# A change to a kernel

A Trainium2 kernel in raw Bass. Each change is traced through the code before it is run; then its result is given, and at the end why.

## The inputs

From the reference program:

~~~python
D_MODEL = 1024
BATCH = 1
SEQ = 2048
DEPTH = 1
DEC_BATCH = 8
DEC_SEQ = 1
PAST_LEN = 16384
PAGE_SIZE = 128
D_MIX = D_MODEL
W_A = D_MIX // 2
W_B = D_MIX - W_A
CHUNK = 128
H_A = 4
P_A = W_A // H_A
GROUP_B = 16
G_B = W_B // GROUP_B
N_STATE = 64
D_IN = 2 * W_A + W_B
N_EXPERTS = 16
N_EXPERT_GROUPS = 4
EXPERTS_PER_GROUP = N_EXPERTS // N_EXPERT_GROUPS
TOP_K = 2
D_FF_EXPERT = D_MODEL // 4
DEEPNORM_ALPHA = (2 * DEPTH) ** 0.25
DEEPNORM_BETA = (8 * DEPTH) ** -0.25
LN_EPS = 1e-5
DT_MIN = 1e-3
DT_MAX = 1e-1
kernel_name = "hymba_gmlp_s5_sharedrouter_moe_step"
~~~

The reference program's inputs, by name, type and shape:

~~~text
x_prompt: float32 [1, 2048, 1024]
x_sample: float32 [8, 1, 1024]
state_ssm_re: float32 [1, 8, 32, 64]
state_ssm_im: float32 [1, 8, 32, 64]
w_in: float32 [1, 1024, 1536]
w_out: float32 [1, 1024, 1024]
ln_v_g: float32 [1, 512]
ln_v_b: float32 [1, 512]
w_s: float32 [1, 4, 128, 128]
b_s: float32 [1, 4, 128]
ssm_a_re: float32 [1, 32, 64]
ssm_a_im: float32 [1, 32, 64]
ssm_log_dt: float32 [1, 32]
ssm_b_re: float32 [1, 32, 64, 16]
ssm_b_im: float32 [1, 32, 64, 16]
ssm_c_re: float32 [1, 32, 16, 64]
ssm_c_im: float32 [1, 32, 16, 64]
ssm_d: float32 [1, 32, 16]
w_glu: float32 [1, 32, 16, 16]
b_glu: float32 [1, 32, 16]
ln1_g: float32 [1, 1024]
ln1_b: float32 [1, 1024]
ln2_g: float32 [1, 1024]
ln2_b: float32 [1, 1024]
w_router: float32 [1024, 16]
router_bias: float32 [16]
w_gate: float32 [1, 16, 1024, 256]
w_up: float32 [1, 16, 1024, 256]
w_down: float32 [1, 16, 256, 1024]
~~~

## The kernel

This version passes the check below. Parts that the changes do not touch are left out, as marked.

~~~python
from contextlib import ExitStack, contextmanager
import concourse.bass as bass
from concourse import mybir
P = 128
F32 = mybir.dt.float32
I32 = mybir.dt.int32
F32R = mybir.dt.float32r
HIGH = -4096
PARTS = ((0, 0), (0, 1), (1, 0))
U32 = mybir.dt.uint32
ACT = mybir.ActivationFunctionType
ALU = mybir.AluOpType
AX = mybir.AxisListType.X
D = 1024
KD = D // P
SEQ = 2048
NS = 8
WA = 512
FT = WA // P
HA = 4
G, Q, N = 32, 16, 64
PAIRS = G // 2
L = 16
# ... lines 24 to 28 left out
CH = SEQ // P
E = 16
EG = 4
FF = 256
# ... lines 33 to 35 left out
ROUND = 12582912.0
PI_IN = 3.1415925
class Place:
    END = 229344
    def __init__(self, nc, at):
        self.nc, self.at = nc, at
    def __call__(self, name, shape, dt=F32):
        size = 4
        for n in shape[1:]:
            size *= n
        assert self.at + size <= self.END, f"{name} ends at {self.at + size}"
        tensor = self.nc.alloc_sbuf_tensor_at(name, shape, dt, offset=self.at)
        self.at += -(-size // 32) * 32
        return tensor
class Chain:
    def __init__(self, engine, sem):
        self.engine, self.sem, self.n, self.base = engine, sem, 0, None
    def value(self):
        return self.n if self.base is None else self.base + self.n
    def __call__(self, instruction):
        instruction.then_inc(self.sem, 1)
        self.n += 1
        self.engine.wait_ge(self.sem, self.value())
    def mark(self, instruction):
        instruction.then_inc(self.sem, 1)
        self.n += 1
    def settle(self):
        self.engine.wait_ge(self.sem, self.value())
    def enter(self, i, per):
        self.before, self.per = self.n, per
        self.base, self.n = i * per + self.before, 0
    def leave(self, times):
        assert self.n == self.per, f"{self.n} steps an iteration, not {self.per}"
        self.base, self.n = None, self.before + times * self.per
def hybrid_step(nc, a, o):
    ctx = ExitStack()
    with ctx, nc.allow_non_contiguous_dma(reason="small parameters are laid out by state"):
        KB = 1024
        keep = Place(nc, 17408)
        def sb(name, shape, dt=F32, where=keep):
            return where(name, shape, dt)
        held = []
        def phase_sem(name):
            held.append(nc.alloc_semaphore(name))
            return held[-1]
        def sems(names):
            return [phase_sem(n) for n in names.split()]
# ... lines 83 to 89 left out
        def dram(name, shape, dt=F32):
            return nc.dram_tensor(name, shape, dt).ap()
        u_dram = dram("u_blocks", [WA, L, K])
        us_dram = dram("u_sample", [NS, WA])
        sq_dram = dram("sq_mats", [PAIRS, P, 2, 4 * P])
        k_dram = dram("k_lags", [(L + HALF - 1) * Q, WA])
# ... lines 96 to 102 stand in the diff
        acc_dram = dram("acc_rows", [SEQ + NS + 2 * P, D])
        ident = sb("ident", [P, P])
# ... lines 105 to 108 left out
        early_at = keep.at
# ... lines 110 to 112 left out
        cb_at = keep.at
# ... lines 114 to 116 left out
        k_lag_at = keep.at
# ... lines 118 to 124 left out
        base = keep.at
# ... lines 126 to 155 left out
        with phase() as ph:
# ... lines 157 to 205 left out
            def _(sp):
# ... lines 207 to 287 left out
            def _(gp):
                gp.memset(ident[:], 0.0).then_inc(id_zero, 1)
                gp.wait_ge(id_zero, 1)
                gp.affine_select(out=ident[:], in_=ident[:], compare_op=ALU.not_equal, fill=1.0, base=0,
                                 pattern=[[-1, P]], channel_multiplier=1).then_inc(id_ready, 1)
# ... lines 293 to 304 left out
                gp.affine_select(out=d_row[:], in_=d_row[:], compare_op=ALU.is_equal, fill=0.0, base=Q - P,
                                 pattern=[[0, G], [-1, Q]], channel_multiplier=1).then_inc(d_masked, 1)
# ... lines 307 to 311 left out
                def q_pair(pair, b):
                    sh = [P, L, Q]
# ... lines 314 to 340 left out
            def _(act):
# ... lines 342 to 413 left out
                def low(c):
                    i = c // 2
                    for h in range(2):
                        part = (slice(None), i % 2, slice(4 * h, 4 * h + 4), slice(c % 2 * P, (c % 2 + 1) * P))
                        dve.wait_ge(x_hi_set, 2 * c + h + 1)
                        v.tensor_tensor(xt[1][part], tp[h][:, :].rearrange("p (k n) -> p k n", k=4),
                                        xt[0][part].bitcast(F32), ALU.subtract).then_inc(x_lo_set, 1)
# ... lines 421 to 725 left out
        with phase() as ph:
# ... lines 727 to 748 left out
            TB = K // 8
# ... lines 750 to 833 left out
                def root(c, b):
                    gp.wait_ge(var_set, c + 1)
                    gp.tensor_tensor(rs[:, b, 1:2], rs[:, b, 0:1], half_n[:], ALU.pow).then_inc(rstd_set, 1)
# ... lines 837 to 865 left out
            def _(dve):
# ... lines 867 to 903 left out
                STEPS = 4 + K.bit_length() - 1
# ... lines 905 to 923 left out
                def gate_tile(c, b):
# ... lines 925 to 927 left out
                    for h in range(HA):
                        part = v.scalar_tensor_tensor(gt[:, b % 2, h * P:(h + 1) * P], pg[b % 2][:, h, :], g_col[:, h:h + 1],
# ... lines 930 to 1032 left out
        with phase() as ph:
# ... lines 1034 to 1051 left out
            ts = sb("ts", [P, 4, PAIRS, NS], where=ps_)
# ... lines 1053 to 1072 left out
            ptr = [ph.enter_context(nc.psum_tensor(f"p_turn{i}", [P, 4, P], F32)) for i in range(2)]
# ... lines 1074 to 1191 left out
            def _(dve):
# ... lines 1193 to 1247 left out
                def carried():
# ... lines 1249 to 1254 left out
                    sh = [P, PAIRS, NS]
# ... lines 1256 to 1288 left out
            def _(pe):
# ... lines 1290 to 1304 left out
                def outputs(pair, slot, first):
# ... lines 1306 to 1315 left out
                    for r in range(2):
                        for g in range(2):
                            rows = slice(g * N, (g + 1) * N)
# ... lines 1319 to 1349 left out
                def carried_in():
                    pe.wait_ge(h0_in, 32)
                    flat = ptr[1][:, :, :].rearrange("p a b -> p (a b)")
# ... lines 1353 to 1401 left out
        TILES = CH + 1
        BIG = 1e30
        ROWS = SEQ + NS
        NT = (2 * ROWS + E * (P - 1)) // P
        GS = 4
        NT += -NT % GS
        late = Place(nc, base + 153 * KB)
        scores = sb("scores", [P, TILES, E], where=late)
        GU = 2 * KD * FF
# ... lines 1411 to 1424 stand in the diff
            z = sb("z", [P, 2, D], where=pt)
            x1 = sb("x1", [P, 2, D], where=pt)
            ax1 = sb("ax1", [P, 2, D], where=pt)
# ... lines 1428 to 1434 left out
            ag = sb("ag1", [P, 2, 2], where=pt)
            rs = sb("rs1", [P, 2, 2], where=pt)
            neg_half = sb("neg_half", [P, 1], where=pt)
# ... lines 1438 to 1444 stand in the diff
            SEL = 6
            w4, w16_, rb = (sb(n, [P, k], where=tmp_s) for n, k in (("w4", EG), ("w16r", E), ("rb", E)))
            s_bi, s_m1, s_mid = (sb(n, [P, SEL, E], where=tmp_s) for n in ("s_bi", "s_m1", "s_mid"))
            s_p6 = sb("s_p6", [P, SEL, EG, 6], where=tmp_s)
# ... lines 1449 to 1457 stand in the diff
            ptr = [ph.enter_context(nc.psum_tensor(f"p_x1t{i}", [P, 4, P], F32)) for i in range(2)]
# ... lines 1459 to 1467 stand in the diff
            wd_high, wd_low = sems("d_wd_high d_wd_low")
            FIRST_D = AUNITS + BUNITS + CUNITS + GUNITS
# ... lines 1470 to 1480 left out
            def high_of(t):
                return yb_r[:, t] if t >= 0 else cb_high[:]
# ... lines 1483 to 1488 stand in the diff
                return (y[:, bass.ds(p - 1, 1)].rearrange("p o f n -> p (o f) n") for y in (ya, yb))
            block = ph.enter_context(nc.Block())
            @block.sync
            def _(sp):
# ... lines 1493 to 1495 left out
                for dst, name in ((g1_row, "ln1_g"), (b1_row, "ln1_b")):
                    sp.dma_start(dst[:], bass.AP(tensor=a[name].tensor, offset=0, ap=[[0, P], [1, D]])).then_inc(row_in, 16)
                sp.dma_start(w_r[:, :, 0:E], a["w_router"].rearrange("(k p) e -> p k e", p=P)).then_inc(wr_in, 16)
                def rows_in(p, b):
                    sp.wait_ge(x1_set, p + 1)
                    sp.dma_start(z[:, b, :], a["x_prompt"][0, bass.ds(p * P + P, P), :]).then_inc(z_in[b], 16)
# ... lines 1502 to 1512 stand in the diff
                stores(1, 1)
                for n in range(2):
                    rows = slice(SEQ + NS + n * P, SEQ + NS + n * P + P)
                    sp.dma_start(acc_dram[rows, :], ax1[:, 1, :]).then_inc(ax1_stored[1], 16)
                def units_in(p):
                    sp.wait_ge(mix_low, p * 2 + 2)
# ... lines 1519 to 1528 left out
                for p in range(2, CH + 1):
# ... lines 1530 to 1532 left out
                    if p < CH - 1:
                        rows_in(p, p % 2)
# ... lines 1535 to 1540 stand in the diff
                    sp.wait_ge(s[0], (CH // 2 + 1) * 16)
                sp.wait_ge(x1_stored[1], CH // 2 * 16)
                sp.wait_ge(ax1_stored[1], (CH // 2 + 2) * 16)
            @block.gpsimd
            def _(gp):
                def low(c, b, n=P):
                    for h, src in enumerate(mixer(c)):
                        part = slice(h * FT, (h + 1) * FT)
                        gp.wait_ge(mix_high, c * 2 + h + 1)
                        gp.tensor_tensor(mixt[1][:, b, part, 0:n], src, mixt[0][:, b, part, 0:n].bitcast(F32),
                                         ALU.subtract).then_inc(mix_low, 1)
                def root(c, b, n=P):
                    gp.wait_ge(var_set, c + 1)
                    gp.tensor_tensor(rs[0:n, b, 1:2], rs[0:n, b, 0:1], neg_half[0:n], ALU.pow).then_inc(rstd_set, 1)
# ... lines 1555 to 1563 left out
                gp.wait_ge(sc_zero, 2)
                gp.affine_select(out=live[:], in_=live[:], compare_op=ALU.is_ge, fill=0.0, base=NS - 1,
                                 pattern=[[0, 1]], channel_multiplier=-1).then_inc(sel_set, 1)
                io = dict(allow_small_or_imprecise_dtypes=True)
                gp.dma_start(rb[:], bass.AP(tensor=a["router_bias"].tensor, offset=0, ap=[[0, P], [1, E]])).then_inc(rb_in, 16)
                gp.iota(w4[:], [[-1, EG]], base=EG, channel_multiplier=0, **io).then_inc(sel_set, 1)
                gp.iota(w16_[:], [[-1, E]], base=E, channel_multiplier=0, **io).then_inc(sel_set, 1)
# ... lines 1571 to 1577 stand in the diff
                root(0, 0, NS)
# ... lines 1579 to 1610 stand in the diff
                    if not first:
                        act.wait_ge(o_prod, c - 1)
                    for h, src in enumerate(mixer(c)):
                        nc.scalar.copy(mixt[0][:, b, h * FT:(h + 1) * FT, 0:n], src).then_inc(mix_high, 1)
# ... lines 1615 to 1673 left out
            def _(dve):
                v = nc.vector
                ch = Chain(dve, ddch)
                def select(lo, n, have, sample=False, rows=P):
                    dve.wait_ge(r_set, have)
                    tt, ts, stt, rd = v.tensor_tensor, v.tensor_scalar, v.scalar_tensor_tensor, v.tensor_reduce
# ... lines 1680 to 1683 left out
                    bi, m1, mid = s_bi[0:rows, 0:n], s_m1[0:rows, 0:n], s_mid[0:rows, 0:n]
                    p6, gs, gq = s_p6[0:rows, 0:n], s_gs[0:rows, 0:n], s_gq[0:rows, 0:n]
                    red, s1, s2 = s_red[0:rows, 0:n], s_s1[0:rows, 0:n], s_s2[0:rows, 0:n]
# ... lines 1687 to 1694 left out
                    def first_max(x, weight, mid, out, k):
                        sh = [rows, n, k]
# ... lines 1697 to 1715 left out
                    if sample:
                        ch.settle()
                        for one in (oh1, oh2):
# ... lines 1719 to 1724 stand in the diff
                    for m in range(2):
                        cols = slice(m * SUP, (m + 1) * SUP)
                        v.scalar_tensor_tensor(z[0:n, b, cols], z[0:n, b, cols], ALPHA, po[b][m][0:n, :], ALU.mult,
                                               ALU.add).then_inc(z_set, 1)
                def norm(c, b, first, half, n=P):
                    dve.wait_ge(z_set, c * 2 + 2)
# ... lines 1731 to 1752 left out
                def units(p):
# ... lines 1754 to 1756 left out
                    for u, t in STEPS_D[p]:
                        v.tensor_tensor(low_of(t), raw_of(t), high_of(t).bitcast(F32), ALU.subtract).then_inc(wd_low, 1)
                dve.wait_ge(row_in, 32)
                residual(0, 0, 0, NS)
                norm(0, 0, True, 0, NS)
                residual(1, 1, 0)
# ... lines 1763 to 1777 stand in the diff
                norm(CH, 0, False, CH // 2)
                turn(CH, 0)
                select(CH + 1 - SEL, SEL, CH + 1, True)
            @block.tensor
            def _(pe):
# ... lines 1783 to 1850 left out
                pe.wait_ge(z_set, CH * 2)
# ... lines 1852 to 1855 left out
                gather_parts(CH, False)
        with phase() as ph:
# ... lines 1858 to 1878 stand in the diff
            spare, nothing = sb("spare_e", [P, 1], where=late), sb("nothing", [P, 1], where=late)
            gi, si = sb("gi", [P, GS], U32, where=late), sb("si", [P, 2], U32, where=late)
# ... lines 1881 to 1883 left out
            sl = sb("sl", [P, 2, FF], where=pt)
            hh = sb("hh", [P, 2, FF], where=pt)
# ... lines 1886 to 1894 stand in the diff
            st2, ag2 = sb("st2", [P, TILES, 2, 6], where=rows), sb("ag2", [P, TILES, 2], where=rows)
            var2, rstd2 = sb("var2", [P, TILES], where=rows), sb("rstd2", [P, TILES], where=rows)
# ... lines 1897 to 1899 left out
            rows = Place(nc, ya_at)
# ... lines 1901 to 1907 left out
            zi_at = base + 53 * KB + 2 * GU * 4
# ... lines 1909 to 1911 left out
            zi_early = sb("zi_early", [P, EARLY, D], where=Place(nc, early_at))
            rows = Place(nc, zi_at)
# ... lines 1914 to 1920 stand in the diff
            pt_xx = ph.enter_context(nc.psum_tensor("p_xt", [P, 2, 4, P], F32))
# ... lines 1922 to 1935 stand in the diff
            added = [phase_sem(f"added{i}") for i in range(2)]
            BY_ACT = 9
# ... lines 1938 to 1956 left out
            def _(sp):
# ... lines 1958 to 1966 left out
                def raw_landed(e):
                    sp.wait_ge(gu_in[e % 2], (e // 2 + 1) * 32)
                    sp.sem_inc(raw_ready, 1)
# ... lines 1970 to 1975 stand in the diff
                    down(e)
                for e in range(2):
# ... lines 1978 to 1997 left out
                sp.wait_ge(te_set, 3)
                real = [sp.value_load(tab_r[0:1, n:n + 1], min_val=16, max_val=NT * 8) for n in range(2)]
                for n in range(2):
                    sp.wait_ge(added[n], real[n])
# ... lines 2002 to 2007 stand in the diff
                for n, c in enumerate(ORDER):
                    if KINDS[n] in "PQ":
                        sp.wait_ge(lifted, 2 * lifts(n))
# ... lines 2011 to 2016 left out
                sp.wait_ge(y_stored, TILES * 16)
            @block.gpsimd
            def _(gp):
                gp.memset(nothing[:], 0.0).then_inc(nothing_set, 1)
                gp.wait_ge(nothing_set, 1)
                def gather(i, b, first):
# ... lines 2023 to 2028 stand in the diff
                    gp.indirect_dma_start(xg[:, b, :], None, x1_dram,
                                          bass.IndirectOffsetOnAxis(ap=gi[:, b:b + 1], axis=0)).then_inc(xg_in[b], 16)
                def add(i, b, first):
                    if first:
                        gp.wait_ge(lists_set, 2)
                    else:
                        gp.wait_ge(added[b], (i - b) * 8)
                    gp.tensor_copy(si[:, b:b + 1], s_idx[:, bass.ds(i, 1)]).then_inc(si_set, 1)
                    gp.wait_ge(si_set, i + 1)
                    gp.wait_ge(yo_act, i + 1)
                    gp.wait_ge(yo_dve, i + 1)
# ... lines 2040 to 2053 stand in the diff
                for b in range(GS):
                    gather(GS + b, b, False)
                    add(b, b % 2, b < 2)
# ... lines 2057 to 2091 left out
            @block.vector
            def _(dve):
                v = nc.vector
# ... lines 2095 to 2141 stand in the diff
                ch(ts(tix[:], tix_row, float(E - 1), None, ALU.min))
                ch(ts(tab[0:1, 1, :], tix[:], 1.0, None, ALU.add))
# ... lines 2144 to 2152 stand in the diff
                for n in range(2):
                    ch(ts(tab_r[:, n:n + 1], te[:, E - 1:E], 1.0 - n, None, ALU.add))
                ch(ts(tab_r[:], tab_r[:], 1, None, ALU.logical_shift_right))
                ch(ts(tab_r[:], tab_r[:], 4, None, ALU.logical_shift_left))
                v.memset(var2[:], 1.0).then_inc(te_set, 1)
                def turn(i, b):
                    for h in range(2):
                        part = slice(h * 4, h * 4 + 4)
                        dve.wait_ge(xt_hi, i * 2 + h + 1)
                        low = tt(xl[:, b, part, :], pt_x[h], xh[:, b, part, :].bitcast(F32), ALU.subtract)
                    low.then_inc(xt_lo, 1)
                def prep(i, slot, cs):
                    for c in cs:
                        at = slice(c * QG, (c + 1) * QG)
                        dve.wait_ge(hi_set, i * 4 + 4 + c + 1)
                        low = tt(wgu[:, slot, 1, at], raw[:, slot, at], wgu[:, slot, 0, at].bitcast(F32), ALU.subtract)
                        low.then_inc(prep_done if c == 3 else low_set, 1)
                def hidden(i, b, first):
# ... lines 2171 to 2177 stand in the diff
                    tt(ht[1][:, b], pt_h[:, :, :], ht[0][:, b].bitcast(F32), ALU.subtract).then_inc(ht_set, 1)
                def result(i, b, first):
# ... lines 2180 to 2182 left out
                    v.tensor_copy(yo[:, b, SUP:D], pd[1][:, :]).then_inc(yo_dve, 1)
                def step(i, b, begun=2, last=False):
# ... lines 2185 to 2243 left out
            def _(act):
# ... lines 2245 to 2273 left out
                def step(i, b, begun=2, last=False):
# ... lines 2275 to 2292 left out
                def result(i, b, first):
                    act.wait_ge(d_prod, i + 2)
                    if not first:
                        act.wait_ge(added[b], (i - b) * 8)
# ... lines 2297 to 2308 stand in the diff
                for i in range(4):
                    step(i, i % 2, i // 2)
# ... lines 2311 to 2359 left out
            @block.tensor
            def _(pe):
# ... lines 2362 to 2388 stand in the diff
                        pe.wait_ge(xt_lo, i)
                    for k in range(KD):
# ... lines 2391 to 2429 left out
                def step(i, g, start=False, last=False):
# ... lines 2431 to 2478 left out
~~~

## The check

Each version is built for the chip and then run in the instruction-level simulator with its race detector on. The run must end, and the outputs must be finite and agree with the reference within bounds. A version can fail by a data race, a semaphore race, a deadlock, NaN or inf, wrong values, a read of memory that it has not written, or a refusal by the build. The simulator fills memory that was never written with NaN and refuses most reads of bytes that still belong to an earlier tile. The race detector takes semaphore waits and drains, with what follows from them, as order. Queue order serves between TensorE's matmuls and transposes, except in the row-tile case below; on another engine it does not order a compute instruction's write after an earlier compute instruction's read, whatever the distance. It also counts as data races, when nothing orders them, two engines on one PSUM bank and 32-partition quadrant, reads included; two matmuls from different row tiles of one tiling mode into one bank and quadrant; and two Pool instructions in which different Q7 cores both read or both write the same 16 partitions, the cores being counted from each operand's start partition. A wait on an engine's compute instruction covers its earlier compute instructions. Most reads of SBUF or PSUM bytes last written under another tensor's name are refused, padding included.

## Change 1, to the kernel above

~~~diff
--- before.py
+++ after.py
@@ -96,7 +96,8 @@
         XH = 2 * P
         NH = SEQ // XH
         xt_dram = [dram(f"x_turned_{n}", [NH, P, KD * XH]) for n in ("high", "low")]
-        x1_dram = dram("x1_rows", [SEQ + NS, D])
+        XW = D + E
+        x1_dram = dram("x1_rows", [SEQ + NS, XW])
         wd_dram = [dram(f"w_down_{n}", [E, P, 4 * SUP]) for n in ("high", "low")]
         wd_src = a["w_down"][0].rearrange("e (p k) (h f) -> e p (k h) f", p=P, h=2)
         NUNITS = 4 * E
@@ -1411,14 +1412,17 @@
         QG = GU // 4
         steady = Place(nc, mixs_at)
         i48, i128 = sb("i48", [P, NT], where=steady), sb("i128", [P, P], where=steady)
-        thr, id1, valid = (sb(n, [P, TILES], where=steady) for n in ("thr", "id1", "valid"))
+        id1, xslot = sb("id1", [P, TILES], where=steady), sb("xslot", [1, NT], where=steady)
         padrow, ones_e = sb("padrow", [P, NT], where=steady), sb("ones_e", [P, E], where=steady)
         below = sb("below", [P, P], F32R, where=steady)
         late_ones = Place(nc, base - P * 4 - 32)
         ones2, less = sb("ones2", [P, P], F32R, where=late_ones), sb("less", [2, 1], where=late_ones)
         assert late_ones.at <= base
-        reset = sb("reset", [P, E, TILES], where=steady)
-        ones_f = sb("ones_f", [P, P], where=steady)
+        CHOICES = {6: (0, 4), 10: (4, 4), 13: (8, 3)}
+        LAST = sum(n for _, n in CHOICES.values())
+        comb = sb("comb", [P, TILES, E], where=steady)
+        cum = sb("cum", [P, LAST + 1, E], F32R, where=steady)
+        ones_f = sb("ones_f", [P, P], where=Place(nc, late.at))
         assert steady.at <= mixs_at + 2 * WA * 4
         with phase() as ph:
             pt = Place(nc, base)
@@ -1438,7 +1442,8 @@
             assert pt.at <= base + 153 * KB, pt.at - base
             kept = Place(nc, k_lag_at)
             oh1, oh2 = (sb(n, [P, TILES, E], where=kept) for n in ("oh1", "oh2"))
-            msk = sb("msk", [P, TILES, E], F32R, where=kept)
+            msk = sb("msk", [P, TILES + 1, E], F32R, where=kept)
+            oh12 = sb("oh12", [P, 2, TILES, E], where=Place(nc, k_lag_at))
             gate_k = sb("gate_k", [P, 2, TILES], where=kept)
             assert kept.at <= k_lag_at + 2 * WA * 4
             tmp_s = Place(nc, us_at)
@@ -1449,9 +1454,11 @@
             s_gs, s_gq = sb("s_gs", [P, SEL, EG], where=tmp_s), sb("s_gq", [P, SEL, EG], where=tmp_s)
             s_red, s_s1, s_s2 = (sb(n, [P, SEL], where=tmp_s) for n in ("s_red", "s_s1", "s_s2"))
             live = sb("live", [P, 1], where=tmp_s)
+            part_k = sb("part_k", [P, 2, SEL, E], where=Place(nc, early_at))
+            assert 2 * SEL * E * 4 <= cb_at - early_at
             RG = P // 4
             w_r = sb("w_r", [P, KD, RG], where=tmp_s)
-            late_d = Place(nc, late.at)
+            late_d = Place(nc, late.at + P * 4)
             rq, fold = sb("rq", [P, P], where=late_d), sb("fold", [P, E], where=late_d)
             assert tmp_s.at <= base - P * 4 - 32
             po = [[ph.enter_context(nc.psum_tensor(f"p_out{i}{n}", [P, SUP], F32)) for n in range(2)] for i in range(2)]
@@ -1459,9 +1466,9 @@
             prt = ph.enter_context(nc.psum_tensor("p_router", [P, E], F32))
             prq = ph.enter_context(nc.psum_tensor("p_parts", [P, P], F32))
             (row_in, wr_in, half_set, mix_high, mix_low, o_prod, z_set, var_set, rstd_set, x1_set, ax1_set, x1_turned, x1t_act,
-             x1t_dve, r_prod, r_set, sc_zero, ddch, rb_in, sel_set, consts, wo_high, wo_low, rq_prod, rq_set, fold_set) = sems("""row1_in wr_in half_set mix_high mix_low o_prod z_set var1_set
+             x1t_dve, r_prod, r_set, sc_zero, ddch, rb_in, sel_set, consts, wo_high, wo_low, rq_prod, rq_set, fold_set, chosen, comb_set, dgch) = sems("""row1_in wr_in half_set mix_high mix_low o_prod z_set var1_set
              rstd1_set x1_set ax1_set x1_turned x1t_act x1t_dve r_prod r_set sc_zero ddch
-             rb_in sel_set consts wo_high wo_low rq_prod rq_set fold_set""")
+             rb_in sel_set consts wo_high wo_low rq_prod rq_set fold_set chosen comb_set dgch""")
             z_in = [phase_sem(f"z_in{i}") for i in range(2)]
             x1_stored = [phase_sem(f"x1_stored{i}") for i in range(2)]
             wd_ld, wd_st = ([phase_sem(f"d_wd_{k}{i}") for i in range(2)] for k in ("in", "stored"))
@@ -1483,6 +1490,14 @@
             def landed(p, of, each):
                 return sum(len(u) for q, u in STEPS_D.items() if q <= p and (q - p) % of == 0) * each
             ax1_stored = [phase_sem(f"ax1_stored{i}") for i in range(2)]
+            comb_stored = phase_sem("comb_stored")
+            def combine(gp, ch, lo, n):
+                at = slice(lo, lo + n)
+                for k, one in enumerate((oh1, oh2)):
+                    ch.mark(gp.tensor_tensor(part_k[:, k, 0:n], one[:, at, :], gate_k[:, k, at].unsqueeze(2).broadcast_to([P, n, E]), ALU.mult))
+                ch.settle()
+                by_rank = comb[:, at, :].rearrange("p t (j g) -> p t g j", g=EG)
+                return gp.tensor_tensor(by_rank, *(part_k[:, k, 0:n].rearrange("p t (g j) -> p t g j", g=EG) for k in range(2)), ALU.add)
             def mixer(p):
                 if isinstance(p, int) and p == 0:
                     return mixs_t[:, 0:FT, :], mixs_t[:, FT:KD, :]
@@ -1502,11 +1517,11 @@
                 def stores(p, b):
                     rows = bass.ds(p * P - P, P)
                     sp.wait_ge(x1_set, p + 1)
-                    sp.dma_start(x1_dram[rows, :], x1[:, b, :]).then_inc(x1_stored[b], 16)
+                    sp.dma_start(x1_dram[rows, 0:D], x1[:, b, :]).then_inc(x1_stored[b], 16)
                     sp.wait_ge(ax1_set, p + 1)
                     sp.dma_start(acc_dram[rows, :], ax1[:, b, :]).then_inc(ax1_stored[b], 16)
                 rows_in(0, 0)
-                sp.dma_start(x1_dram[SEQ:, :], x1[0:NS, 0, :]).then_inc(x1_stored[0], 16)
+                sp.dma_start(x1_dram[SEQ:, 0:D], x1[0:NS, 0, :]).then_inc(x1_stored[0], 16)
                 sp.wait_ge(ax1_set, 1)
                 sp.dma_start(acc_dram[SEQ:SEQ + NS, :], ax1[0:NS, 0, :]).then_inc(ax1_stored[0], 16)
                 rows_in(1, 1)
@@ -1535,6 +1550,12 @@
                     stores(p, p % 2)
                     if p - 2 in STEPS_D:
                         units_out(p - 2)
+                    if p - 2 in CHOICES:
+                        lo, n = CHOICES[p - 2]
+                        sp.wait_ge(comb_set, list(CHOICES).index(p - 2) + 1)
+                        sp.dma_start(x1_dram[lo * P:(lo + n) * P, D:].rearrange("(t p) e -> p t e", p=P),
+                                     comb[:, lo:lo + n, :]).then_inc(comb_stored, 16)
+                sp.wait_ge(comb_stored, len(CHOICES) * 16)
                 for b in range(2):
                     sp.wait_ge(wd_st[b], landed(CH + b, 2, 32))
                 for s in (x1_stored, ax1_stored):
@@ -1571,7 +1592,9 @@
                 for part in (oh1, oh2, gate_k):
                     gp.memset(part[:], 0.0).then_inc(sel_set, 1)
                 gp.wait_ge(sel_set, 6)
-                gp.tensor_copy(msk[:], oh1[:]).then_inc(sel_set, 1)
+                gp.tensor_copy(msk[:, 0:TILES], oh1[:]).then_inc(sel_set, 1)
+                gp.tensor_copy(msk[:, TILES:], oh1[:, 0:1]).then_inc(sel_set, 1)
+                gp.tensor_copy(cum[:, 0:1], oh1[:, 0:1]).then_inc(sel_set, 1)
                 gp.memset(neg_half[:], -0.5).then_inc(half_set, 1)
                 gp.wait_ge(half_set, 1)
                 low(2, 0)
@@ -1579,32 +1602,38 @@
                 low(3, 1)
                 root(1, 1)
                 gp.iota(i48[:], [[1, NT]], base=0, channel_multiplier=0, **io).then_inc(consts, 1)
-                gp.iota(i128[:], [[1, P]], base=0, channel_multiplier=0, **io).then_inc(consts, 1)
-                gp.iota(thr[:], [[P, TILES]], base=0, channel_multiplier=0, **io).then_inc(consts, 1)
+                gp.iota(i128[:], [[2, P]], base=1 - P, channel_multiplier=0, **io).then_inc(consts, 1)
                 gp.iota(id1[:], [[P, TILES]], base=1, channel_multiplier=1, **io).then_inc(consts, 1)
                 gp.iota(padrow[:], [[0, NT // 2], [P, 2]], base=ROWS + 1, channel_multiplier=1, **io).then_inc(consts, 1)
-                gp.memset(valid[:], 1.0).then_inc(consts, 1)
+                gp.iota(xslot[:], [[0, NT // GS], [XW, GS]], base=D, channel_multiplier=0, **io).then_inc(consts, 1)
                 gp.memset(ones_f[:], 1.0).then_inc(consts, 1)
                 gp.memset(ones_e[:], 1.0).then_inc(consts, 1)
-                gp.memset(reset[:], 1.0).then_inc(consts, 1)
+                gp.iota(less[:], [[0, 1]], base=0, channel_multiplier=-1, **io).then_inc(consts, 1)
+                gp.wait_ge(consts, 8)
+                gp.tensor_copy(ones2[:], ones_f[:]).then_inc(consts, 1)
                 gp.wait_ge(consts, 9)
-                gp.memset(reset[:, :, 0:1], 0.0).then_inc(consts, 1)
-                gp.affine_select(out=valid[:, CH:CH + 1], in_=valid[:, CH:CH + 1], compare_op=ALU.is_ge, fill=0.0,
-                                 base=NS - 1, pattern=[[0, 1]], channel_multiplier=-1).then_inc(consts, 1)
-                gp.tensor_copy(ones2[:], ones_f[:]).then_inc(consts, 1)
-                gp.iota(less[:], [[0, 1]], base=0, channel_multiplier=-1, **io).then_inc(consts, 1)
-                gp.wait_ge(consts, 13)
                 gp.affine_select(out=ones_f[:], in_=ones_f[:], compare_op=ALU.is_gt, fill=0.0, base=0,
                                  pattern=[[1, P]], channel_multiplier=-1).then_inc(consts, 1)
-                gp.wait_ge(consts, 14)
+                gp.wait_ge(consts, 10)
                 gp.tensor_copy(below[:], ones_f[:]).then_inc(consts, 1)
-                with gp.Fori(1, CH // 2 - 1) as i:
-                    for b in range(2):
-                        low(i * 2 + 2 + b, b)
-                        root(i * 2 + b, b)
+                ch = Chain(gp, dgch)
+                gp.wait_ge(sel_set, 9)
+                def count(step):
+                    lo, n = CHOICES[step]
+                    gp.wait_ge(chosen, list(CHOICES).index(step) + 1)
+                    combine(gp, ch, lo, n).then_inc(comb_set, 1)
+                    for t in range(lo, lo + n):
+                        ch(gp.tensor_tensor(cum[:, t + 1], cum[:, t].bitcast(F32), msk[:, t].bitcast(F32), ALU.add))
+                for p in range(2, CH - 2):
+                    low(p + 2, p % 2)
+                    root(p, p % 2)
+                    if p - 2 in CHOICES:
+                        count(p - 2)
                 low(CH, 0)
-                for p in range(CH - 2, CH + 1):
-                    root(p, p % 2)
+                root(CH - 2, 0)
+                root(CH - 1, 1)
+                count(CH - 3)
+                root(CH, 0)
             @block.scalar
             def _(act):
                 def high(c, b, first=False, n=P):
@@ -1719,6 +1748,7 @@
                             ch.mark(ts(one[:, CH, :], one[:, CH, :], live[:, 0:1], None, ALU.mult))
                         ch(ts(gate_k[:, :, CH], gate_k[:, :, CH], live[:, 0:1], None, ALU.mult))
                     ch(tt(ms, o1, o2, ALU.add))
+                    dve.sem_inc(chosen, 1)
                 def residual(c, b, half, n=P):
                     dve.wait_ge(z_in[b], (half + 1) * 16)
                     dve.wait_ge(o_prod, c + 1)
@@ -1763,15 +1793,16 @@
                 dve.wait_ge(wg_stored, GUNITS * 32)
                 turn(0, 0, True, NS)
                 norm(1, 1, True, 0)
-                CHOICES = {6: (0, 4), 10: (4, 4), 13: (8, 3)}
                 for c in range(2, CH):
                     residual(c, c % 2, c // 2)
                     turn(c - 1, 1 - c % 2, c == 2)
                     norm(c, c % 2, False, c // 2)
                     units(c - 2)
                     if c == 4:
-                        dve.wait_ge(sel_set, 7)
+                        dve.wait_ge(sel_set, 9)
                         dve.wait_ge(rb_in, 16)
+                        dve.wait_ge(consts, 11)
+                        ch(v.tensor_scalar(i128[:], i128[:], 0.5, None, ALU.mult))
                     if c in CHOICES:
                         select(*CHOICES[c], c - 1)
                 residual(CH, 0, CH // 2)
@@ -1858,21 +1889,18 @@
             pt = Place(nc, base)
             def tmp(name, shape, dt=F32):
                 return sb(name, shape, dt, where=pt)
-            m1, pos = tmp("m1", [P, TILES, E]), tmp("pos", [P, TILES, E])
-            tot_e, inc_e = (tmp(n, [P, E, TILES]) for n in ("tot_e", "inc_e"))
-            red = tmp("red", [P, 2, TILES])
-            rowf, tilef = (tmp(n, [P, 2, TILES]) for n in ("rowf", "tilef"))
-            posi, posj = tmp("posi", [P, 2, TILES], I32), tmp("posj", [P, 2, TILES], I32)
+            pos, mine = tmp("pos", [P, TILES, E]), tmp("mine", [P, 2, TILES, E])
+            red, rowf, tilef = (tmp(n, [P, 2, TILES]) for n in ("red", "rowf", "tilef"))
+            first = tmp("first", [P, E])
             nt, te = tmp("nt", [P, E]), tmp("te", [P, E])
             past, of_tile, tix, tsl = tmp("past", [P, E]), tmp("of_tile", [P, 2]), tmp("tix", [1, NT]), tmp("tsl", [1, NT])
             lst, pad = tmp("lst", [P, NT]), tmp("pad", [P, NT])
-            tilehot, hot = tmp("tilehot", [P, 2, TILES, 2, NT]), tmp("hot", [P, 2, TILES, NT])
+            hot = tmp("hot", [P, 2, TILES, NT], F32R)
             assert pt.at <= base + 35 * KB, pt.at - base
-            rowhot = sb("rowhot", [P, 2, TILES, P], where=Place(nc, base + 35 * KB))
-            gates = sb("gates", [P, NT], where=late)
+            rowhot = sb("rowhot", [P, 2, TILES, P], F32R, where=Place(nc, base + 35 * KB))
             g_idx, s_idx = sb("g_idx", [P, NT], U32, where=late), sb("s_idx", [P, NT], U32, where=late)
-            small = Place(nc, base + 51 * KB)
-            tab = sb("tab", [P, 5, NT], I32, where=small)
+            small = Place(nc, base + 51 * KB + 512)
+            tab = sb("tab", [P, 6, NT], I32, where=small)
             tab_r = sb("tab_r", [P, 2], I32, where=small)
             assert small.at <= base + 53 * KB
             tab_e = sb("tab_e", [P, E], I32, where=late)
@@ -1886,9 +1914,9 @@
             ht = [sb(f"ht_{n}", [P, 2, 2, P], F32R, where=pt) for n in ("high", "low")]
             assert pt.at <= base + 32 * KB
             pt = Place(nc, base + 35 * KB)
-            xg = sb("xg", [P, GS, D], where=pt)
-            assert pt.at <= base + 53 * KB
-            assert pt.at <= base + 51 * KB
+            xg = sb("xg", [P, GS, XW], where=pt)
+            xg_all = sb("xg_all", [P, GS * XW], where=Place(nc, base + 35 * KB))
+            assert pt.at <= base + 51 * KB + 512
             rows = Place(nc, base + 35 * KB)
             g2_row, b2_row = sb("g2_row", [P, D], where=rows), sb("b2_row", [P, D], where=rows)
             rows = Place(nc, base + 32 * KB)
@@ -1914,7 +1942,8 @@
             b_high, b_parts = (sb(n, [2, D], F32R, where=rows) for n in ("b_high", "b_parts"))
             diag = sb("diag", [P, 2, P], where=rows)
             assert rows.at <= zi_at + EARLY * D * 4
-            b_both = sb("b_both", [2, D], where=Place(nc, base + 47 * KB))
+            b_both = sb("b_both", [2, D], where=Place(nc, zi_at + 3 * D * 4))
+            assert rows.at <= zi_at + 3 * D * 4
             def row_of(c):
                 return zi_early[0:tokens(c), c, :] if c < EARLY else zi[0:tokens(c), c, :]
             pg = [ph.enter_context(nc.psum_tensor(f"p_gu{i}", [P, 2, FF], F32)) for i in range(2)]
@@ -1922,14 +1951,14 @@
             pt_x = [pt_xx[:, h] for h in range(2)]
             pt_h = ph.enter_context(nc.psum_tensor("p_ht", [P, 2, P], F32))
             pd = [ph.enter_context(nc.psum_tensor(f"p_d{i}", [P, SUP], F32)) for i in range(2)]
-            p_ls = ph.enter_context(nc.psum_tensor("p_list", [P, 2, NT], F32))
+            p_ls = ph.enter_context(nc.psum_tensor("p_list", [P, NT], F32))
             (nothing_set, cnt_prod, tables_set, hot_set, list_prod, lists_set, raw_ready, wd_ready, hi_set, prep_done,
              edch, gi_set, si_set, x_turned, xt_hi, xt_lo, gu_prod, silu_set, h_set, h_turned, ht_set, d_prod, yo_act,
              yo_dve, te_set, row2_in, half_set, var_set, rstd_set, g_set, centred, scaled, shifted, y_stored,
-             tile_set, tile_turned, diag_set, lift_prod, lifted, b_split, mean_set, ssq_set, fdch, spun, ht_high, low_set, id_set, row_set, ids_put, gates_put) = sems("""nothing_set cnt_prod tables_set2 hot_set list_prod
+             tile_set, tile_turned, diag_set, lift_prod, lifted, b_split, mean_set, ssq_set, fdch, spun, ht_high, low_set, row_set, comb_set, comb_in, egch) = sems("""nothing_set cnt_prod tables_set2 hot_set list_prod
              lists_set raw_ready wd_ready w_high_set prep_done edch gi_set si_set xg_turned xg_act xg_dve gu_prod silu_set hh_set h_turned
              ht_set d_prod yo_act yo_dve te_set row2_in half2_set var2_set rstd2_set g_set centred scaled shifted
-             y_stored tile_set tile_turned diag_set lift_prod lifted b_split mean_set ssq_set fdch spun ht_high w_low_set id_set row_set ids_put gates_put""")
+             y_stored tile_set tile_turned diag_set lift_prod lifted b_split mean_set ssq_set fdch spun ht_high w_low_set row_set comb_set2 comb_in egch""")
             acc_in = [phase_sem(f"acc_in{c}") for c in range(TILES)]
             gu_in = [phase_sem(f"gu_in{i}") for i in range(2)]
             wd_in = [phase_sem(f"wd_in{i}") for i in range(2)]
@@ -1970,6 +1999,9 @@
                 def down_landed(e):
                     sp.wait_ge(wd_in[e % 2], (e // 2 + 1) * 32)
                     sp.sem_inc(wd_ready, 1)
+                sp.wait_ge(comb_set, 1)
+                sp.dma_start(x1_dram[LAST * P:SEQ, D:].rearrange("(t p) e -> p t e", p=P), comb[:, LAST:CH, :]).then_inc(comb_in, 16)
+                sp.dma_start(x1_dram[SEQ:, D:], comb[0:NS, CH, :]).then_inc(comb_in, 16)
                 for e in range(2):
                     gate_up(e)
                 for e in range(2):
@@ -2002,6 +2034,7 @@
                 rows_in([c for c in ORDER if c < EARLY or c == CH])
                 sp.wait_ge(prep_done, NT)
                 sp.wait_ge(x_turned, NT)
+                sp.wait_ge(h_set, NT - 2)
                 for dst, name in ((g2_row, "ln2_g"), (b_both, "ln2_b"), (b2_row, "ln2_b")):
                     sp.dma_start(dst[:], bass.AP(tensor=a[name].tensor, offset=0, ap=[[0, dst.shape[0]], [1, D]])).then_inc(row2_in, 16)
                 rows_in([c for c in ORDER if EARLY <= c < CH])
@@ -2023,6 +2056,7 @@
                     if not first:
                         gp.wait_ge(xg_in[b], (i - b) * (16 // GS))
                         gp.wait_ge(x_turned, i - GS + 1)
+                        gp.wait_ge(h_set, i - GS + 1)
                     gp.tensor_copy(gi[:, b:b + 1], g_idx[:, bass.ds(i, 1)]).then_inc(gi_set, 1)
                     gp.wait_ge(gi_set, i + 1)
                     gp.tensor_tensor(spare[:], nothing[:], nothing[:], ALU.add)
@@ -2040,14 +2074,8 @@
                     gp.tensor_tensor(spare[:], nothing[:], nothing[:], ALU.add)
                     gp.indirect_dma_start(acc_dram, bass.IndirectOffsetOnAxis(ap=si[:, b:b + 1], axis=0),
                                           yo[:, b, :], None, compute_op=ALU.add).then_inc(added[b], 16)
-                st_ = [P, TILES, NT]
-                gp.wait_ge(id_set, 1)
-                for k in range(2):
-                    gp.wait_ge(hot_set, k + 1)
-                    gp.tensor_tensor(tilehot[:, k, :, 0, :], hot[:, k], id1[:].unsqueeze(2).broadcast_to(st_), ALU.mult).then_inc(ids_put, 1)
-                rest = [P, TILES - BY_ACT, NT]
-                gp.tensor_tensor(tilehot[:, 1, BY_ACT:, 1, :], hot[:, 1, BY_ACT:], gate_k[:, 1, BY_ACT:].unsqueeze(2).broadcast_to(rest),
-                                 ALU.mult).then_inc(ids_put, 1)
+                combine(gp, Chain(gp, egch), LAST, SEL).then_inc(comb_set, 1)
+                gp.wait_ge(comb_in, 32)
                 gp.wait_ge(lists_set, 1)
                 for b in range(GS):
                     gather(b, b, True)
@@ -2095,47 +2123,37 @@
                 ch = Chain(dve, edch)
                 tt, ts, stt, rd = v.tensor_tensor, v.tensor_scalar, v.scalar_tensor_tensor, v.tensor_reduce
                 dve.wait_ge(cnt_prod, 1)
-                cnt, pre = (pd[n][:, 0:TILES * E].rearrange("p (t g j) -> p t g j", g=EG, j=E // EG) for n in (1, 0))
-                by_rank = "p (j g) t -> p t g j"
-                ch(v.tensor_copy(tot_e[:].rearrange(by_rank, g=EG), cnt))
-                flat = "p e t -> p (e t)"
-                ch(v.tensor_tensor_scan(inc_e[:].rearrange(flat), reset[:].rearrange(flat), tot_e[:].rearrange(flat), 0.0,
-                                        ALU.mult, ALU.add))
-                by_e = [P, E, TILES]
-                ch(tt(reset[:], inc_e[:, :, TILES - 1:TILES].broadcast_to(by_e), thr[:].unsqueeze(1).broadcast_to(by_e), ALU.is_gt))
-                ch(rd(nt[:], reset[:], axis=AX, op=ALU.add))
-                ch(ts(nt[:], nt[:], 1.0, None, ALU.max))
+                pre = pd[0][:, 0:TILES * E].rearrange("p (t e) -> p t e", e=E)
+                cnt = pd[0][:, TILES * E:(TILES + 1) * E].rearrange("p (g j) -> p j g", g=EG)
+                by_rank = "p (j g) -> p j g"
+                HALF_TILE = (P - 1) / 2
+                ch(ts(nt[:].rearrange(by_rank, g=EG), cnt, HALF_TILE, 1.0 / P, ALU.add, ALU.mult))
+                ch(ts(nt[:], nt[:], ROUND, None, ALU.add))
+                ch(ts(nt[:], nt[:], -ROUND, 1.0, ALU.add, ALU.max))
                 ch(v.tensor_tensor_scan(te[:], ones_e[:], nt[:], 0.0, ALU.mult, ALU.add))
-                ts(tab_e[:], te[:], 1.0, None, ALU.add).then_inc(te_set, 1)
-                ch(tt(nt[:], te[:], nt[:], ALU.subtract))
-                ch(tt(inc_e[:], inc_e[:], tot_e[:], ALU.subtract))
-                ch(stt(inc_e[:], nt[:].unsqueeze(2).broadcast_to(by_e), float(P), inc_e[:], ALU.mult, ALU.add))
-                ch(tt(pos[:].rearrange("p t (g j) -> p t g j", g=EG), pre, inc_e[:].rearrange(by_rank, g=EG), ALU.add))
-                for k, oh in enumerate((oh1, oh2)):
-                    ch(tt(m1[:], oh[:], pos[:], ALU.mult))
-                    ch(rd(red[:, k, :], m1[:], axis=AX, op=ALU.add))
-                ch(v.tensor_copy(posi[:], red[:]))
-                ch(ts(posj[:], posi[:], P - 1, None, ALU.bitwise_and))
-                ch(v.tensor_copy(rowf[:], posj[:]))
-                ch(ts(posj[:], posi[:], 7, None, ALU.logical_shift_right))
-                ch(v.tensor_copy(tilef[:], posj[:]))
-                tt(id1[:], id1[:], valid[:], ALU.mult).then_inc(id_set, 1)
-                sh, st_ = [P, TILES, P], [P, TILES, NT]
-                dve.wait_ge(id_set, 1)
+                ch(stt(first[:].rearrange("p (g j) -> p j g", g=EG), te[:].rearrange(by_rank, g=EG), -HALF_TILE / P,
+                       nt[:].rearrange(by_rank, g=EG), ALU.add, ALU.subtract))
+                ch(stt(pos[:], first[:].unsqueeze(1).broadcast_to([P, TILES, E]), float(P), pre, ALU.mult, ALU.add))
+                ch(tt(mine[:], oh12[:], pos[:].unsqueeze(1).broadcast_to([P, 2, TILES, E]), ALU.mult))
+                ch(rd(red[:], mine[:], axis=AX, op=ALU.add))
+                ch(ts(tilef[:], red[:], 1.0 / P, ROUND, ALU.mult, ALU.add))
+                ch(ts(tilef[:], tilef[:], -ROUND, None, ALU.add))
+                ch.mark(stt(rowf[:], tilef[:], -float(P), red[:], ALU.mult, ALU.add))
+                st_ = [P, TILES, NT]
                 for k in range(2):
                     tt(hot[:, k], i48[:].unsqueeze(1).broadcast_to(st_), tilef[:, k, :].unsqueeze(2).broadcast_to(st_),
                        ALU.is_equal).then_inc(hot_set, 1)
-                for k in range(2):
-                    tt(rowhot[:, k], i128[:].unsqueeze(1).broadcast_to(sh), rowf[:, k, :].unsqueeze(2).broadcast_to(sh),
-                       ALU.is_equal).then_inc(row_set, 1)
+                    ch.settle()
+                    for c in range(TILES):
+                        ts(rowhot[:, k, c], i128[:], rowf[:, k, c:c + 1], id1[:, c:c + 1], ALU.is_equal, ALU.mult).then_inc(row_set, 1)
                 ch(ts(past[:], te[:], id1[:, 0:1], None, ALU.is_lt))
                 rd(of_tile[:, 0:1], past[:], axis=AX, op=ALU.add).then_inc(tile_set, 1)
                 ch(tt(past[:], past[:], te[:], ALU.mult))
                 rd(of_tile[:, 1:2], past[:], axis=AX, op=ALU.max).then_inc(tile_set, 1)
+                ts(tab_e[:], te[:], 1.0, None, ALU.add).then_inc(te_set, 1)
                 dve.wait_ge(list_prod, 1)
-                ch(ts(lst[:], p_ls[:, 0, :], -1.0, None, ALU.add))
-                ch(ts(pad[:], lst[:], 0.0, None, ALU.max))
-                v.tensor_copy(g_idx[:], pad[:]).then_inc(lists_set, 1)
+                ts(g_idx[:], p_ls[:, :], -1.0, 0.0, ALU.add, ALU.max).then_inc(lists_set, 1)
+                ch(ts(lst[:], p_ls[:, :], -1.0, None, ALU.add))
                 dve.wait_ge(tile_turned, 1)
                 tix_row, tfl_row = (pg[1][0:1, k, 0:NT] for k in range(2))
                 ch(ts(tab[0:1, 3, :], tfl_row, 1.0, None, ALU.add))
@@ -2144,9 +2162,8 @@
                 ch(ts(tab[0:1, 0, :], tab[0:1, 1, :], 1, None, ALU.bitwise_and))
                 ch(v.tensor_copy(tsl[:], tab[0:1, 0, :]))
                 ch(ts(tab[0:1, 2, :], tsl[:], -1.0, 1.0, ALU.mult, ALU.add))
+                ch(tt(tab[0:1, 5, :], tix[:], xslot[:], ALU.add))
                 ts(tab[0:1, 4, :], tix[:], 2.0, float(E), ALU.add, ALU.min).then_inc(te_set, 1)
-                ch(v.tensor_copy(gates[:], p_ls[:, 1, :]))
-                dve.wait_ge(lists_set, 1)
                 ch(stt(pad[:], lst[:], 0.0, padrow[:], ALU.is_lt, ALU.mult))
                 ch(tt(pad[:], lst[:], pad[:], ALU.add))
                 v.tensor_copy(s_idx[:], pad[:]).then_inc(lists_set, 1)
@@ -2171,7 +2188,8 @@
                     dve.wait_ge(silu_set, i + 1)
                     if not first:
                         dve.wait_ge(h_turned, i - 1)
-                    v.scalar_tensor_tensor(hh[:, b, :], pg[b][:, 1, :], gates[:, bass.ds(i, 1)], sl[:, b, :], ALU.mult,
+                    at = dve.value_load(tab[0:1, 5, bass.ds(i, 1)], min_val=D, max_val=GS * XW - 1)
+                    v.scalar_tensor_tensor(hh[:, b, :], pg[b][:, 1, :], xg_all[:, bass.ds(at, 1)], sl[:, b, :], ALU.mult,
                                            ALU.mult).then_inc(h_set, 1)
                 def tail(i, b, first):
                     dve.wait_ge(ht_high, i + 1)
@@ -2297,12 +2315,6 @@
                     nc.scalar.copy(yo[:, b, 0:SUP], pd[0][:, :]).then_inc(yo_act, 1)
                 act.wait_ge(raw_ready, 1)
                 high(1)
-                act.wait_ge(hot_set, 1)
-                for c in range(TILES):
-                    nc.scalar.mul(tilehot[:, 0, c, 1, :], hot[:, 0, c, :], gate_k[:, 0, c:c + 1]).then_inc(gates_put, 1)
-                act.wait_ge(hot_set, 2)
-                for c in range(BY_ACT):
-                    nc.scalar.mul(tilehot[:, 1, c, 1, :], hot[:, 1, c, :], gate_k[:, 1, c:c + 1]).then_inc(gates_put, 1)
                 act.wait_ge(te_set, 2)
                 act.wait_ge(lists_set, 2)
                 turn_b(0, 0)
@@ -2362,27 +2374,31 @@
                 t = nc.tensor
                 pe.sem_inc(d_prod, 1)
                 flat = msk[:].rearrange("p t e -> p (t e)")
-                t.matmul(pd[0][:, 0:TILES * E], below[:], flat, start=True, stop=True)
-                t.matmul(pd[1][:, 0:TILES * E], ones2[:], flat, start=True, stop=True).then_inc(cnt_prod, 1)
+                t.matmul(pd[0][:, 0:(TILES + 1) * E], below[:], flat, start=True, stop=False)
+                t.matmul(pd[0][:, 0:LAST * E], ones2[:], cum[:, 0:LAST].rearrange("p t e -> p (t e)"), start=False, stop=False)
+                rest = pd[0][:, 0:(TILES + 1) * E].rearrange("p (t e) -> p t e", e=E)
+                n = TILES + 1 - LAST
+                t.matmul(rest[:, LAST:], ones2[:], cum[:, LAST:LAST + 1].broadcast_to([P, n, E]), start=False, stop=False)
+                for c in range(LAST, TILES):
+                    n = TILES - c
+                    mm = t.matmul(rest[:, c + 1:], ones2[:], msk[:, c:c + 1].broadcast_to([P, n, E]), start=False, stop=(c == TILES - 1))
+                mm.then_inc(cnt_prod, 1)
                 def idle_products(n):
                     for _ in range(n):
                         mm = t.matmul(pt_h[:, 0, :], ident[:], ident[:], start=True, stop=True)
                     mm.then_inc(spun, 1)
-                idle_products(48)
+                idle_products(18)
                 for k in range(2):
-                    pe.wait_ge(row_set, k + 1)
-                    pe.wait_ge(ids_put, (1, 3)[k])
-                    pe.wait_ge(gates_put, (TILES, TILES + BY_ACT)[k])
+                    pe.wait_ge(hot_set, k + 1)
                     for c in range(TILES):
-                        mm = t.matmul(p_ls[:, :, :].rearrange("p a b -> p (a b)"), rowhot[:, k, c, :],
-                                      tilehot[:, k, c].rearrange("p a b -> p (a b)"), start=(k == 0 and c == 0),
-                                      stop=(k == 1 and c == TILES - 1))
+                        pe.wait_ge(row_set, k * TILES + c + 1)
+                        mm = t.matmul(p_ls[:, :], rowhot[:, k, c], hot[:, k, c], start=(k + c == 0), stop=(k == 1 and c == TILES - 1))
                 mm.then_inc(list_prod, 1)
                 pe.wait_ge(tile_set, 2)
                 for k in range(2):
                     mm = t.transpose(pg[1][0:1, k, 0:P], of_tile[:, k:k + 1], ident[:])
                 mm.then_inc(tile_turned, 1)
-                idle_products(32)
+                idle_products(10)
                 def turn(i, b, first):
                     pe.wait_ge(xg_in[b], (i - b) * (16 // GS) + 16)
                     if not first:
~~~

### Trace

1. The hunks in order.
- `x1_dram` rows widen from `D` to `XW = D + E` = 1040.
- Steady tensors: `thr`, `valid` and `reset` go. `xslot`, `comb` and `cum` come. `ones_f` moves to `late.at`.
- Phase d: `msk` gets an 18th tile. `oh12` is placed at `k_lag_at`, `part_k` at `early_at`, and `late_d` moves up 512 bytes. Semaphores `chosen`, `comb_set`, `dgch` and `comb_stored` are new, with a helper `combine`.
- SP: x1 stores go to columns 0:D, and `comb` stores are added.
- Pool: constants change, and the `Fori` is unrolled with `count`.
- DVE: `sem_inc(chosen)`, and `i128` is halved.
- Last phase: `mine`, `first`, F32R `hot` and `rowhot`, wider `xg`, alias `xg_all`, a sixth `tab` row, a smaller `p_ls`, a moved `b_both`, a last combine, a new count product, and the `tilehot` work removed on Pool and ACT.

2. Steady space. NT = (4112 + 2032)//128 = 48. The bytes are 192 + 512 + 96 + 192 + 192 + 64 + 512 + 1088 + 768 = 3616, under 4096. The kept group is 1088 + 1088 + 1152 + 160 = 3488, also under 4096. `xg` is 4·1040·4 = 16640, and 16·1024 + 512 = 16896 is available. `part_k` needs 768 bytes, guarded by an assert on lines whose values are left out. `ones_f` sits after `scores`, and `late_d` starts 512 bytes later, so neither overlaps the other.

3. Pool constants. Before `wait_ge(consts, 8)` the increments are i48, i128, id1, padrow, xslot, ones_f, ones_e and less, which is 8. `ones2` makes 9, the select 10 and `below` 11. DVE waits for 11 before halving `i128`, so that write follows the iota. `sel_set` has 6 before the copies and 9 after them; both DVE and Pool wait for 9.

4. Does `count` race or stick? At Pool p = 8, `count(6)` waits `chosen` ≥ 1, given by DVE at c = 6 after `ch(tt(ms...))` has settled. `combine` marks two products, settles, then adds. The next `part_k` write comes after waited `cum` steps, and a wait on a later Pool instruction covers the add. `cum` runs t = 0..10, writing indices 1..11 of 12. SP at p = 8, 12 and 15 waits `comb_set` 1, 2 and 3. The third comes from `count(13)` after `root(15)`; `root(15)` needs `var_set` 16, whose rows were already loaded, and SP's own `x1_set` 16 follows from it. No cycle forms.

5. Could the new early `cum` write hit `mixs_t` readers? It follows the wait on `sel_set` ≥ 6. The placement of `mixs_t` and the early Pool products are in left-out lines, so no fault can be drawn from them.

6. Who writes the gate columns of `x1_dram`? Tiles 0–3, 4–7 and 8–10 go out in phase d, with `comb_stored` ≥ 48 awaited. Tiles 11–15 and the 8 sample rows go out in the last phase after `comb_set2` 1. Pool waits `comb_in` ≥ 32 before any gather. All 2056 rows have 1040 columns written.

7. Counts. The below-product opens the bank over 288 columns. The `cum[0:11]` product adds prefixes for tiles 0–10, `cum[11]` adds to tiles 11–17, and products of `msk[c]` for c = 11..16 add to later tiles. Tile 17 has zero mask and ends as the total. Every later product has start=False over columns already written, so it accumulates as the Trainium skill's PSUM page describes. F32R operands here are 0, 1 or at most 11.

8. Rounding. nt = round((cnt + 63.5)/128): cnt 128 gives 1.496→1 and 129 gives 1.504→2. Positions are offset by −63.5, so pos/128 lies within 0.496 of its tile. `i128` holds −63.5..63.5 in unit steps, matching `rowf`. A masked row has red 0, which equals none of the half-integers. Ids up to 2056 need 12 significant bits, which is what clearing the low 12 bits by HIGH = -4096 suggests F32R keeps. The values hold.

9. List order. `rowhot` raises `row_set` 34 times, and PE waits k·17 + c + 1 up to 34, with `hot_set` k + 1. `rowf` is marked and then settled before `rowhot` reads it. The removed ACT and Pool waits belong to `tilehot`, which no longer exists. `te_set` keeps its three increments.

10. The new view `oh12`. The allocation is `oh12 = sb("oh12", [P, 2, TILES, E], where=Place(nc, k_lag_at))`, a second named tensor over 2176 bytes. `oh1` covers the first 1088 and `oh2` the next 1088, so geometry is exact with no padding. Does anything write under the name `oh12`? Pool writes `for part in (oh1, oh2, gate_k): gp.memset(part[:], 0.0)`, and DVE's `select` writes `oh1` and `oh2` (the sample loop is `for one in (oh1, oh2)`). No printed line writes `oh12`. The read is `ch(tt(mine[:], oh12[:], ...))` on DVE in the last phase. Its bytes were last written as `oh1` and `oh2`, and the check refuses most reads of bytes last written under another tensor's name.

11. The same question for `xg_all`. It lies at `base + 35 * KB` over `xg`. The indirect gather writes `xg[:, b, :]`, and `hidden` reads `xg_all[:, bass.ds(at, 1)]`. `at` is 1024 + slot·1040 + rank, at most 4159, in bounds, and reuse is held by the added `h_set` waits. Order and address are right, but the name is again not the writer's. This comes later than step 10.

12. Ranking. Semaphore counts, arithmetic and space come out whole. The `oh12` read is certain on every schedule and comes before the first gather. It is refused as bytes of another tensor, with the `xg_all` read the second instance. The forecast is a refused read, the remaining doubt being whether the overlay names are treated as separate tensors.

Verdict before the run: it reads memory that it has not written, or goes out of bounds (chance of passing: 30 in 100).

### Result

The version read memory that it had not written, or went out of bounds.

~~~text
RuntimeError: Attempt to read data for sbuf tensor oh12_6390 (id: 155) accessed memory that's potentially conflicting with
  - oh1_6387 (line 47, 
~~~

## Trying a fix

Step 10 found this fault: `oh12_6390` is refused over `oh1_6387`, before the cut. Step 11's `xg_all` repeats it. Each pair needs one owner: views keep addresses and the joint product, whereas splitting the product would drop the joined read.

~~~diff
--- before.py
+++ after.py
@@ -1442,7 +1442,7 @@
             assert pt.at <= base + 153 * KB, pt.at - base
             kept = Place(nc, k_lag_at)
-            oh1, oh2 = (sb(n, [P, TILES, E], where=kept) for n in ("oh1", "oh2"))
+            oh12 = sb("oh12", [P, 2, TILES, E], where=kept)
+            oh1, oh2 = (oh12[:, k] for k in range(2))
             msk = sb("msk", [P, TILES + 1, E], F32R, where=kept)
-            oh12 = sb("oh12", [P, 2, TILES, E], where=Place(nc, k_lag_at))
             gate_k = sb("gate_k", [P, 2, TILES], where=kept)
             assert kept.at <= k_lag_at + 2 * WA * 4
@@ -1916,5 +1916,5 @@
             pt = Place(nc, base + 35 * KB)
             xg = sb("xg", [P, GS, XW], where=pt)
-            xg_all = sb("xg_all", [P, GS * XW], where=Place(nc, base + 35 * KB))
+            xg_all = xg[:, :, :].rearrange("p g d -> p (g d)")
             assert pt.at <= base + 51 * KB + 512
             rows = Place(nc, base + 35 * KB)
~~~

Writers and readers now share one tensor, `oh12` or `xg`. The 2176 bytes at `k_lag_at` and the 16640 of `xg` stay where they were, so no space total or semaphore count moves. The risks are a left-out line that needs `oh1` as a tensor rather than a view, the register-held index into the flattened `xg`, and a later fault hidden by the refusal, likely around `b_both`. The printed uses all slice, so a pass is likely. Chance of passing: 77 in 100.

The patched version failed with a data race.

~~~text
RaceCondition: Single-core race (core 0)
WRITE(xg_high_8445) without proper synchronization with prior op READ(te_8427) which is DVE instruction #1429, but this WRITE is only synchronized with DVE instructions through #1427.
Prior Instruction I-9278 : DVE TensorScalarPtr wait:S[edch]>=24 out=[dt.int32@tab_r_8439_set+1:[[2, 128], [1, 1]]] in=[dt.float32@te_8427_set+15:[[16, 128], [1, 1]], 0] op0=AluOpType.add reverse0=False op1=AluOpType.bypass reverse1=False apply_transpose=False is_tensor_scalar_addr=False is_scalar_tensor_tensor=False is_tensor_tensor_scan=False negate_second_output=False  update:S[edch]++1
Current Instruction I-10312 : ACT TensorCopy out=[dt.float32r@xg_high_8445_set+512:[[2048, 128], [1, 512]]] in=[dt.float32@p_xt_set+512:[[1024, 128], [1, 512]]]  update:S[xg_act]++1
~~~

### A second try, on top of the first

The run refuses neither view: the naming fault is gone, and a race that it hid now shows. The new temporaries put `te` at 1088 + 2176 + 3·160 + 2·64 = 3872 bytes past `base`. `xg_high` likely starts at `base`; the ACT copy from +512 fills bytes 2048 to 4095, over it. DVE reads `te` twice for `tab_r` after `s_idx` raises `lists_set` to 2. That copy is #1427, so the second read is #1429. ACT waits only `te_set` 2 and `lists_set` 2, hence its cover ends there. The smaller temporaries set this off. The third `te_set` increment, on the `var2` memset, follows both settled reads, so ACT needs that count. Other printed temporaries are last read by #1427.

~~~diff
--- before.py
+++ after.py
@@ -2316,5 +2316,5 @@
                 act.wait_ge(raw_ready, 1)
                 high(1)
-                act.wait_ge(te_set, 2)
+                act.wait_ge(te_set, 3)
                 act.wait_ge(lists_set, 2)
                 turn_b(0, 0)
~~~

`te_set` reaches 3 with the `var2` memset, and the chained `tab_r` steps before it wait only on DVE itself, so the longer wait closes the race and adds no cycle. SP already waits for the same count. The remaining risk is a further overlap from the moved temporaries or from `b_both`, or an `xg_all` fault, that this race stopped the run from reaching. Chance of passing: 73 in 100.

The patched version passed the check.

The last run confirms both views, both mended reads and the longer wait together; it shows nothing of a chip. The patch cures the race: waiting for `te_set` 3 orders ACT after both reads of `te`, and also after the two shifts of `tab_r` and the `var2` memset. "ACT waits only `te_set` 2 and `lists_set` 2" leaves out `raw_ready`, which orders none of these reads. That `xg_high` starts at `base` is a guess at a left-out line, marked as such.

## Why change 1 failed

The first rule comes from the check: most reads of bytes last written under another tensor's name are refused. Before the change two products read `oh1` and `oh2` by their own names, and the gates were one tensor `gates`. Only the checker objects to that read: by the code, the two halves lie exactly end to end at the addresses that `oh12` reads, and `cnt_prod` stands before the read. So the views satisfy a bookkeeping rule and change no value.

The second rule is order: an engine may reuse scratch bytes after a wait that covers their last reader, and a count raised before that reader does not cover it. The old temporaries put `te` at 4·1088 + 5·160 + 64 = 5216 bytes past `base`. If `xg_high` starts at `base`, that is in its second slot, filled by a later turn. This gap is in the program, not in names. No chip run is shown.

The trace in hindsight. The forecast was right. Step 10 decided it: the printed `oh12` allocation, the writes through `oh1` and `oh2`, and the read for `mine`. Step 11 named `xg_all` as a second instance; the run stopped earlier, and the patched version has one tensor there.

Step 12's statement that semaphore counts come out whole was wrong: the trace never placed `te`, and the second run showed that ACT's counts no longer covered its last read. Step 9 checked that `te_set` keeps three increments, but not which of them ACT needs after the shrinking of the scratch. Step 5 rested on left-out lines, and step 8's reading of `HIGH` was a guess. The result settles the doubt about overlay names.

To carry over. When a change adds a second named allocation over existing tensors, check before each read under which name the bytes were last written; matching addresses do not satisfy this checker. When a change moves scratch, place each tensor that moved and check that the next writer of its bytes is ordered after its last use.
